# A change to a kernel

A Trainium2 kernel in raw Bass. Each change is traced through the code before it is run; then its result is given, and at the end why.

## The inputs

From the reference program:

~~~python
D_MODEL = 1024
BATCH = 1
SEQ = 256
DEPTH = 2
GRID_W = 64
CTX_LEN = 256
N_MIXERS = 2
N_MAMBA = (DEPTH + 1) // 2
N_HYENA = DEPTH // 2
DEEPNORM_ALPHA = (2 * DEPTH) ** 0.25
DEEPNORM_BETA = (8 * DEPTH) ** -0.25
LN_EPS = 1e-5
RMS_EPS = 1e-5
SSM_INNER = 2 * D_MODEL
SSM_HEAD_DIM = 64
SSM_HEADS = SSM_INNER // SSM_HEAD_DIM
SSM_GROUPS = 4
SSM_STATE = 128
SSM_CHUNK = 128
SSM_CONV = 3
SSM_CONV_DIM = SSM_INNER + 2 * SSM_GROUPS * SSM_STATE
SSM_IN_DIM = SSM_INNER + SSM_CONV_DIM + 2 * SSM_HEADS
HYENA_ORDER = 2
HYENA_SHORT = 3
HYENA_EMB = 33
HYENA_FF = 64
HYENA_INNER_MLPS = 2
HYENA_STEEP_DECAY = 0.3
HYENA_GENTLE_DECAY = 1.5
HYENA_TARGET = 1e-2
HYENA_NORM_EPS = 1e-6
PEER_HEADS = 8
PEER_NKEYS = 128
PEER_EXPERTS = PEER_NKEYS * PEER_NKEYS
PEER_DK = 256
PEER_TOPK = 16
PEER_BLOCK = 128
kernel_name = 'hybrid_ssd_hyena_peer_dit'
~~~

The reference program's inputs, by name, type and shape:

~~~text
x: float32 [1, 256, 1024]
c: float32 [1, 1024]
ctx: float32 [1, 256, 1024]
c_ctx: float32 [1024]
ada_w: float32 [2, 1024, 6144]
ada_b: float32 [2, 6144]
ln_g: float32 [2, 2, 1024]
ln_b: float32 [2, 2, 1024]
m_w_in: float32 [1, 1024, 5184]
m_conv_w: float32 [1, 3, 3, 3072]
m_conv_b: float32 [1, 3072]
m_a_log: float32 [1, 2, 32]
m_dt_bias: float32 [1, 2, 32]
m_d: float32 [1, 32]
m_norm_w: float32 [1, 2048]
m_w_out: float32 [1, 2048, 1024]
h_w_in: float32 [1, 1024, 3072]
h_conv_w: float32 [1, 3, 3072]
h_conv_b: float32 [1, 3072]
h_f_w1: float32 [1, 33, 64]
h_f_b1: float32 [1, 64]
h_f_w2: float32 [1, 2, 64, 64]
h_f_b2: float32 [1, 2, 64]
h_f_w3: float32 [1, 64, 4096]
h_freq: float32 [1, 64]
h_bias: float32 [1, 2, 1024]
h_w_out: float32 [1, 1024, 1024]
p_wq: float32 [2, 1024, 2048]
p_k1: float32 [2, 8, 128, 128]
p_k2: float32 [2, 8, 128, 128]
p_u: float32 [2, 16384, 1024]
p_v: float32 [2, 16384, 1024]
~~~

## The kernel

This version passes the check below. Parts that the changes do not touch are left out, as marked.

~~~python
import math
from contextlib import ExitStack
import concourse.bass as bass
from concourse import mybir
F32 = mybir.dt.float32
F32R = mybir.dt.float32r
U32 = mybir.dt.uint32
ACT = mybir.ActivationFunctionType
ALU = mybir.AluOpType
AX = mybir.AxisListType
P = 128
D = 1024
KD = D // P
T = 256
TT = T // P
GRID_W = 64
ROWS = T // GRID_W
DEPTH = 2
ALPHA = (2 * DEPTH) ** 0.25
EPS = 1e-5
INNER = 2 * D
HEADS = 32
HD = 64
GROUPS = 4
HPG = HEADS // GROUPS
GW = HPG * HD
XBC_CT = (INNER + 2 * GROUPS * P) // P
CTX_CT = XBC_CT - GROUPS
GATES = (2, 5)
PARTS = 6
# ... lines 31 to 40 stand in the diff
HY_FF = 64
HY_EMB = 33
PH = 8
NK = 128
TOPK = 16
NROW = 2 * PH
BLK = 256
RING = 4
HYENA_RING = 5
SPLIT = {"xbc": 0, "mout": XBC_CT}
HYENA_BLOCKS = (8, 9, 10, 11, 0, 1, 2, 3, 4, 5, 6, 7)
HYENA_DOTS = (2, 2, 2, 2, 3, 3, 3, 3, 3, 3, 3, 3)
PSTEPS = TT * PH
UNITS = PSTEPS * TOPK
PAIR = 2
UVR = 8
DIAG = 8
LOWEST = -3.0e38
V_CW, V_CB, V_NW = 0, 216, 240
V_HCW, V_HCB, V_HB, V_C, V_AB = 256, 328, 352, 368, 384
V_LAG = V_AB + DEPTH * ADA_TILES
V_COLS = V_LAG + TT
C_ID, C_LE, C_GE, C_LT, C_GT, C_ONE, C_IOTA = range(7)
H_FR, H_FI, H_BZ, H_C0, H_INV, H_WS, H_WD, H_W1 = 0, 512, 1024, 1280, 1536, 2560, 2688, 2816
H_COLS = 2944
FC_WS, FC_WD, FC_W1, FC_COLS = 1536, 1664, 1792, 1920
PIECES = 2 * ORDER
SPECTRA = ((0, 256, 0), (P, 256, 0), (1024, P, 1), (512 + P, 256, 1), (1280, P, 0))
(DC_F0, DC_F1, DC_F2, DC_B1, DC_B0, DC_B3, DC_IF2, DC_IF3, DC_IB2, DC_IB3, DC_TF2, DC_TB3) = range(12)
class BankPlan:
    def __init__(self):
        self.count = [0] * 8
        self.where = {}
    def use(self, key, bank):
        assert key not in self.where, key
        self.where[key] = (bank, self.count[bank], 0)
        self.count[bank] += 1
    def loop(self, rounds, uses):
        per = [sum(b == bank for _, b in uses) for bank in range(8)]
        seen = [0] * 8
# ... lines 81 to 110 left out
def build_in(nc, A, out, ctx):
# ... lines 112 to 122 left out
    lnb = sb(ctx, "ln_gain_bias", [P, 2, D])
    gate = [sb(ctx, f"gate{j}", [P, D]) for j in range(2)]
    s_col = sb(ctx, "silu_c_columns", [P, KD, 2])
    s_row = sb(ctx, "silu_c_row", [P, D])
    dotj = sb(ctx, "modulation_products", [P, D])
    ada = [sb(ctx, f"modulation_columns{l}", [P, PARTS, KD]) for l in range(DEPTH)]
    ada_c = sb(ctx, "context_modulation_columns", [P, 2, KD])
    lnt = sb(ctx, "layer_norm_tmp", [P, 2, 512])
    small = sb(ctx, "layer_norm_small", [P, TT, 24])
    banks = ctx.enter_context(nc.psum_tensor("bank", [P, 8, 512], F32))
    ps = [banks[:, b, :] for b in range(8)]
    ident = cst[:, C_ID, :]
    with ExitStack() as s:
        hT = sb(s, "mixer_input_T", [P, KD, 2 * T])
        bcT = sb(s, "BC_T", [P, 8, T])
        work = sb(s, "conv_work_or_state2", [P, 4096])
        btok = sb(s, "B_tokens", [P, 4, GROUPS * P])
        dtb = sb(s, "dt_bias", [2 * HEADS, 1])
        aneg = sb(s, "a_log_rows", [P, 2 * HEADS])
        dskip = sb(s, "d_skip_rows", [P, HEADS])
        dt_t = sb(s, "dt", [P, 4, 2 * HEADS])
        a_t = sb(s, "a", [P, 4, 2 * HEADS])
        dec = sb(s, "decays", [P, 12, HEADS])
        wst = sb(s, "state_weights", [P, 6, HEADS])
        ss = sb(s, "rms", [P, 24])
        with ExitStack() as x:
            xtok = sb(x, "x_tokens", [P, 4, INNER])
            with ExitStack() as q:
                hThi = sb(q, "mixer_input_T_hi", [P, KD, 2 * T], F32R)
                hTlo = sb(q, "mixer_input_T_lo", [P, KD, 2 * T], F32R)
                whi = [sb(q, f"weights_hi{j}", [P, KD, P], F32R) for j in range(2)]
                wlo = [sb(q, f"weights_lo{j}", [P, KD, P], F32R) for j in range(2)]
            with ExitStack() as q:
                aM = [sb(q, f"a_masked{j}", [P, HPG, P]) for j in range(2)]
                EM0 = [sb(q, f"decay_times_cb{j}", [P, HPG, P]) for j in range(2)]
                xw = [sb(q, f"x_weighted{j}", [P, INNER]) for j in range(2)]
                S1 = sb(q, "state_ctx", [P, 2, INNER])
        with ExitStack() as x:
            sb(x, "first_x_tokens", [P, 2, INNER])
            omhi = whi + [sb(x, f"out_weights_hi{j}", [P, KD, P], F32R) for j in range(2)]
            omlo = wlo + [sb(x, f"out_weights_lo{j}", [P, KD, P], F32R) for j in range(2)]
# ... lines 164 to 170 stand in the diff
    cbm = hT[:, 6:8, 0:P]
    front_rows = [w.rearrange("p (m c) -> p m c", m=2) for w in (
        xtok[:, 0, :], xtok[:, 3, :], btok[:, :, :].rearrange("p a b -> p (a b)"), xw[0][:, :], xw[1][:, :])]
    c_rows = [s_row[:, :], work[:, 3072:4096]]
    zs = [work[:, j * 512:(j + 1) * 512] for j in range(2)]
    diagonal0 = [work[:, (1 + j) * D:(2 + j) * D] for j in range(2)]
    ubuf = [work[:, j * 1536:j * 1536 + 512] for j in range(2)]
    cacc = [work[:, j * 1536 + 512:j * 1536 + 1024] for j in range(2)]
    xc = [work[:, j * 1536 + 1024:j * 1536 + 1536] for j in range(2)]
    fv = hT[0:HY_FF, 4, 0:8]
    fw1 = hT[0:HY_EMB, 4, 64:128]
    fw2 = hT[0:HY_FF, 4, 128:256].rearrange("p (j b) -> p j b", j=2)
    feat = hT[0:HY_EMB, 5, 0:T]
    hid = hT[0:HY_FF, 0:4, 0:T]
    S2 = work[:, :].rearrange("p (a b) -> p a b", a=2)
    yv = xtok[:, 0:2, :]
    uThi, uTlo = (x[:, :, :].rearrange("p a b -> p (a b)").rearrange("p (a b) -> p a b", a=16) for x in (hThi, hTlo))
    gate.append(sb(ctx, "gate2", [P, D]))
    with ExitStack() as s:
        uv = [sb(s, f"expert_rows{j}", [P, 2 * D]) for j in range(UVR)]
        tT = sb(s, "t_T", [P, KD, T])
        qT = [sb(s, f"q_T{j}", [P, 2, T]) for j in range(2)]
        kT = sb(s, "keys_T", [P, NROW, P])
        sc = sb(s, "scores", [P, TT, PH, 2, NK])
        left = sb(s, "scores_left", [P, 2, NK])
        topv = sb(s, "top_values", [P, 2, TOPK])
        topi = sb(s, "top_indices", [P, 2, TOPK], U32)
        topf = sb(s, "top_indices_f", [P, 2, TOPK])
        cand = sb(s, "candidates", [P, TOPK * TOPK])
        cand_left = sb(s, "candidates_left", [P, TOPK * TOPK])
        selv = sb(s, "selected_scores", [P, PSTEPS, TOPK])
        seli = sb(s, "selected_positions", [P, TOPK], U32)
        posr = sb(s, "position_parts", [P, 2, TOPK], U32)
        posf = sb(s, "position_parts_f", [P, 2, TOPK])
        pick = sb(s, "position_one_hot", [P, 2, TOPK, TOPK])
        pair = sb(s, "selected_pair", [P, 2, TOPK])
        chosen = sb(s, "chosen_experts", [P, PSTEPS, TOPK], U32)
        gexp = sb(s, "gate_exponentials", [P, PSTEPS, TOPK])
        gsum = sb(s, "gate_sums", [P, PSTEPS, 2])
# ... lines 210 to 323 left out
    for i, b in enumerate(HYENA_BLOCKS):
        plan.use(("hu", b), 6 + i % 2)
        if i in (4, 6, 9, 10):
            plan_vtok(*((0, 0), (0, 1), (1, 0), (1, 1))[(4, 6, 9, 10).index(i)])
        if i in (5, 6, 10, 11):
            plan_vs(*((0, 0), (0, 1), (1, 0), (1, 1))[(5, 6, 10, 11).index(i)])
        if i in (7, 8):
            plan_inv(0, i - 7)
        if i == 8:
            for h in range(2):
                plan.use(("gate", 1, 0, h), 2 + h)
    plan_inv(1, 0)
    plan_inv(1, 1)
    for h in range(2):
        plan.use(("gate", 1, 1, h), 4 + h)
    for j in range(4):
        plan.use(("hout", j), (6, 7, 0, 1)[j])
    plan_peer(1)
    weight_ring = Ring(wring, [sem(f"weight_block{s}_loaded") for s in range(RING)])
    hyena_ring = Ring(hring, [sem(f"hyena_weight_block{s}_loaded") for s in range(HYENA_RING)])
    def columns(name, b):
        return A[name][b].rearrange("p (k c) -> p k c", k=KD)
    def rows(name, b):
        return A[name][b].rearrange("p (k c) -> p k c", k=2)
    place = {}
    w_used = sem("weight_blocks_used")
    used = [0]
    def by_count():
        used[0] += 1
        return w_used, used[0]
    def by_bank(key):
        b, n = plan(key)
        return full[b], n + 1
    def stage(name, b0, aps, done, ring=weight_ring):
        for n, ap in enumerate(aps):
            place[name, b0 + n] = ring.add(ap, done(b0 + n))
    def split_done(name, n):
        return sem("weights_lo"), SPLIT[name] + 2 * (n + 1)
    ada_dots = [4 * FRONT_ROWS]
    def stage_ada(l, b0, b1, ring=weight_ring):
        for b in range(b0, b1):
            ada_dots[0] += 2
            place[f"ada{l}_rows", b] = ring.add(rows(f"ada_rows{l}", b), (sem("modulation_rows_used"), ada_dots[0]))
# ... lines 367 to 375 stand in the diff
        stage("z", b, [columns("m_in_blocks", b)], lambda n: by_bank(("z", n)))
        upto = 9 + sum(Z_DOTS[:b + 1]) // 2
        stage_ada(0, staged, upto)
# ... lines 379 to 387 stand in the diff
    for i, b in enumerate(HYENA_BLOCKS):
        stage("hin", b, [columns("h_in_blocks", b)], lambda n: by_bank(("hu", n)), hyena_ring)
        upto = 8 + (sum(HYENA_DOTS[:i + 1]) + 1) // 2
        stage_ada(1, staged, upto, hyena_ring)
        staged = upto
    stage("hout", 0, [rows("h_out_blocks", b) for b in range(4)], lambda n: by_bank(("hout", 3)), hyena_ring)
    stage(("wq", 1), 0, [columns("wq_blocks1", b) for b in range(8)], lambda n: by_bank(("q", 1, n) if n else ("q0", 1, 1)))
    uv_loaded = [sem(f"expert_rows{j}_loaded") for j in range(UVR)]
    phase = sem("phase_ended")
    def phase_end(eng, n):
        eng.drain().then_inc(phase, 1)
        eng.wait_ge(phase, 5 * n)
    def wait_read(eng, key, i=0):
        b, n = plan(key, i)
        eng.wait_ge(read[b], n + 1)
    def wait_full(eng, key, i=0):
        b, n = plan(key, i)
        eng.wait_ge(full[b], n + 1)
        return b
    def unit(l, s_, k):
        n = l * UNITS + s_ * TOPK + k
        return n, n % UVR, 16 * (n // UVR + 1)
    def half_block(name, q):
        ring, n = place[name, q // 2]
        w = ring.buffers[ring.slot(n)[0]]
        if name == "mout":
            return w[:, (q % 2) * D:(q % 2 + 1) * D].rearrange("p (k c) -> p k c", k=KD)
        return w[:, :].rearrange("p (k c) -> p k c", k=KD)[:, :, (q % 2) * P:(q % 2 + 1) * P]
    def block_in(eng, at):
        ring, n = at
        slot, loaded = ring.slot(n)
        eng.wait_ge(ring.loaded[slot], loaded)
        return ring.buffers[slot]
    def weights_lo(eng, tt, name, hi, lo, q):
        eng.wait_ge(sem("weights_hi"), SPLIT[name] + q + 1)
        j = q % len(hi)
        tt(lo[j][:, :, :], half_block(name, q), hi[j][:, :, :].bitcast(F32), ALU.subtract).then_inc(sem("weights_lo"), 1)
    def conv_tile(q):
        return CONV_TILES[q]
    def conv_tap(q, i, j):
# ... lines 428 to 431 left out
    def _(sp):
# ... lines 433 to 443 left out
        def ln_rows(l, j):
            sp.wait_ge(sem("layer_norms_done"), TT * (2 * l + j))
            sp.dma_start(lnb[:, 0, :], A["ln_g"][l, j].partition_broadcast(P)).then_inc(sem("ln_rows_in"), 16)
            sp.dma_start(lnb[:, 1, :], A["ln_b"][l, j].partition_broadcast(P)).then_inc(sem("ln_rows_in"), 16)
# ... lines 448 to 521 left out
    def _(pe):
# ... lines 523 to 552 left out
                last.then_inc(w_used, 1)
        last.then_inc(full[b], 1)
        def step_rows():
            pe.wait_ge(sem("dt_weights_lo"), 1)
            b = begin("dt_rows")
            for k in range(KD):
                for n, (lhs, rhs) in enumerate(((dthi, hThi), (dthi, hTlo), (dtlo, hThi))):
                    last = mm(ps[b][0:2 * HEADS, :], lhs[:, k, :], rhs[:, k, :], start=(k + n == 0), stop=(k == KD - 1 and n == 2))
            last.then_inc(full[b], 1)
        def step_columns():
            pe.wait_ge(sem("constants_in"), 16)
            wait_read(pe, "dt_rows")
            b = begin("dt")
            for t in range(4):
                last = nc.tensor.transpose(ps[b][:, t * 64:(t + 1) * 64], dtrow[:, t * P:(t + 1) * P], ident[0:2 * HEADS, 0:2 * HEADS])
            last.then_inc(full[b], 1)
        def decay_sums():
            pe.wait_ge(sem("a_ready"), 1)
            b = begin("decay")
            F, B = slice(0, HEADS), slice(HEADS, 2 * HEADS)
            for n, terms in enumerate([
                [(C_GT, 0, F), (C_ONE, 1, F)], [(C_GT, 1, F)], [(C_GT, 2, F)],
                [(C_LT, 1, B), (C_ONE, 0, B)], [(C_LT, 0, B)], [(C_LT, 3, B)],
                [(C_LE, 2, F)], [(C_LE, 3, F)], [(C_GE, 2, B)], [(C_GE, 3, B)], [(C_ONE, 2, F)], [(C_ONE, 3, B)],
            ]):
                for j, (m, c, h) in enumerate(terms):
                    last = mm(ps[b][:, n * HEADS:(n + 1) * HEADS], cst[:, m, :], a_t[:, c, h],
                              start=(j == 0), stop=(j == len(terms) - 1))
            last.then_inc(full[b], 1)
        for q in range(XBC_CT):
            pe.wait_ge(sem("weights_lo"), q + 1)
            b = begin(("xbc", q))
            c0 = 0 if q in CONV_WITH_CTX else T
            for k in range(KD):
                if q == 0:
                    pe.wait_ge(sem("mixer_input_lo"), k + 1)
                for n, (lhs, rhs) in enumerate(((whi, hThi), (whi, hTlo), (wlo, hThi))):
                    last = mm(ps[b][:, c0:2 * T], lhs[q % 2][:, k, :], rhs[:, k, c0:2 * T], start=(k + n == 0), stop=(k == KD - 1 and n == 2))
            last.then_inc(full[b], 1)
            if q == 0:
# ... lines 593 to 599 stand in the diff
                n = CONV_WITH_CTX.index(r)
                pe.wait_ge(sem("conv_silu"), r + 1)
                b = begin(("xT", n))
                for t in range(4):
                    last = nc.tensor.transpose(ps[b][:, t * P:(t + 1) * P], xc[n % 2][:, t * P:(t + 1) * P], ident)
                last.then_inc(full[b], 1)
        for d in range(2):
            chunks = (0, 1, 2) if d == 0 else (1, 0, 3)
            for n, c in enumerate(chunks):
                j = 3 * d + n
                if j:
                    pe.wait_ge(sem("x_weighted"), GROUPS + j)
                for g in range(GROUPS):
                    if j == 0:
                        pe.wait_ge(sem("x_weighted"), g + 1)
                    if n == 0:
                        b = begin(("S1", d, g))
                    elif n == 2:
                        b = begin(("S2", d, g))
                    else:
                        b = plan(("S1", d, g))[0]
                    last = mm(ps[b][:, :], btok[:, c, g * P:(g + 1) * P], weighed[j % 3][:, g * GW:(g + 1) * GW],
                              start=(n != 1), stop=(n != 0))
                    if n:
                        last.then_inc(full[b], 1)
                    elif g == GROUPS - 1:
                        last.then_inc(sem("x_weighted_first_used"), 1)
        def mix(i):
            c, g = divmod(i, GROUPS)
            pe.wait_ge(sem("x_dt"), 2 * i + 2)
            pe.wait_ge(sem("mixing_ready"), 2 * i + 2)
            b = begin(("ydiag", c, g))
            for h in range(HPG):
                for d in range(2):
                    last = mm(ps[b][:, h * HD:(h + 1) * HD], EM[i % 2][d][:, h, :], xdt[i % 2][d][:, h * HD:(h + 1) * HD],
                              start=(d == 0), stop=(d == 1))
            last.then_inc(full[b], 1)
        for i in range(2 * GROUPS):
            c, g = divmod(i, GROUPS)
            ct_ = bcT[:, 4 + g, c * P:(c + 1) * P]
# ... lines 640 to 680 left out
        for k in range(INNER // P):
            if k == 6:
                normed_transposes(3)
            elif k == 14:
# ... lines 685 to 687 left out
            for t in range(TT):
                for h in range(2):
                    b = begin(("mout", 2 * t + h)) if k == 0 else plan(("mout", 2 * t + h))[0]
                    for n, (lhs, rhs) in enumerate(((uThi, omhi), (uThi, omlo), (uTlo, omhi))):
# ... lines 692 to 731 left out
        def peer(l):
# ... lines 733 to 771 left out
            def filter_products(m, second, k):
# ... lines 773 to 780 left out
                elif not second and k == 14:
                    pe.wait_ge(sem("filter_squares"), m + 1)
                    b = begin(("hnorm", m))
                    for j, w in enumerate((FC_WS, FC_W1, FC_WD, FC_W1)):
                        last = mm(ps[b][:, :], fc[:, w:w + P], sqr[:, j, :], start=(j == 0), stop=(j == 3))
                    last.then_inc(full[b], 1)
                elif second and k in (1, 3, 7, 9, 11):
# ... lines 788 to 847 left out
        def signal_spectrum(o, h):
# ... lines 849 to 852 left out
            for n in (2 * h, 2 * h + 1):
                f = n % 2
                for part, col in enumerate((H_FR, H_FI)):
# ... lines 856 to 931 left out
    def _(act):
# ... lines 933 to 942 left out
            act.wait_ge(sem("sine_argument"), j + 1)
            f(hid[:, 0, :], hid[:, 3, :], ACT.Sin).then_inc(sem("sine"), 1)
        def gate_copy(l, j):
            for h in range(2):
                copy_out(("gate", l, j, h), gate[j + l * j][:, h * 512:(h + 1) * 512])
        def weights_hi(name, hi, q, used):
            j = len(hi)
            block_in(act, place[name, q // 2])
            if q >= j:
                used(q - j)
            f(hi[q % j][:, :, :], half_block(name, q), ACT.Copy).then_inc(sem("weights_hi"), 1)
        def xbc_used(q):
            wait_full(act, ("xbc", q))
        weights_hi("xbc", whi, 0, xbc_used)
        act.wait_ge(sem("dt_weights_in"), 16)
        f(dthi, wdt, ACT.Copy).then_inc(sem("dt_weights_hi"), 1)
        act.wait_ge(sem("tokens_in"), 16)
        act.wait_ge(sem("context_columns"), 3)
        for k in range(KD + 2):
            if k < KD:
                f(hT[:, k, 0:T], hT[:, k, 0:T], ACT.Identity, scale=ada_c[:, 1, k:k + 1], bias=ada_c[:, 0, k:k + 1]).then_inc(sem("context_modulated"), 1)
            if k >= 2:
                act.wait_ge(sem("context_modulated"), k - 1)
                act.wait_ge(sem("latent_modulated"), k - 1)
                f(hThi[:, k - 2, :], hT[:, k - 2, :], ACT.Copy).then_inc(sem("mixer_input_hi"), 1)
        weights_hi("xbc", whi, 1, xbc_used)
        def step_exponential():
            act.wait_ge(sem("scan_rows_in"), 32)
            f(aneg[:], aneg[:], ACT.Exp)
            wait_read(act, "dt")
            f(dtw[:, 1, :], dtw[:, 0, :], ACT.Abs).then_inc(sem("dt_abs"), 1)
            act.wait_ge(sem("dt_abs"), 1)
            f(dtw[:, 1, :], dtw[:, 1, :], ACT.Exp, scale=-1.0).then_inc(sem("dt_exp"), 1)
        for q in range(XBC_CT + 1):
            if q == 1:
                act.wait_ge(sem("dt_in"), 16)
                copy_out("dt_rows", dtrow, lambda b: b[0:2 * HEADS, :], ACT.Identity, bias=dtb[:, 0:1])
            elif q == 5:
                step_exponential()
# ... lines 982 to 988 stand in the diff
                c0 = 0 if q in CONV_WITH_CTX else T
                b = wait_full(act, ("xbc", q))
                if q >= 2:
                    act.wait_ge(sem("conv_done"), q - 1)
                    act.wait_ge(sem("conv_silu"), q - 1)
                f(ubuf[q % 2][:, c0:2 * T], ps[b][:, c0:2 * T], ACT.Copy)
                f(cacc[q % 2][:, c0:2 * T], ps[b][:, c0:2 * T], ACT.Identity, scale=conv_tap(q, 1, 1),
                  bias=vec[:, V_CB + ct:V_CB + ct + 1]).then_inc(read[b], 1)
                if q + 2 < XBC_CT:
                    weights_hi("xbc", whi, q + 2, xbc_used)
            r = q - 1
            if r >= 0:
                act.wait_ge(sem("conv_done"), r + 1)
                ct = conv_tile(r)
                if ct >= INNER // P:
                    last = f(bcT[:, ct - INNER // P, :], cacc[r % 2][:, T:2 * T], ACT.Silu)
                if r in CONV_WITH_CTX:
                    n = CONV_WITH_CTX.index(r)
                    if n >= 2:
                        wait_full(act, ("xT", n - 2))
                    last = f(xc[n % 2], cacc[r % 2], ACT.Silu)
                last.then_inc(sem("conv_silu"), 1)
            r = q - 2
            if r in CONV_WITH_CTX:
                n, ct = CONV_WITH_CTX.index(r), conv_tile(r)
                dst = btok[:, :, (ct - INNER // P) * P:(ct - INNER // P + 1) * P] if ct >= INNER // P else xtok[:, :, ct * P:(ct + 1) * P]
                copy_out(("xT", n), dst, lambda b: b[:, :].rearrange("p (t c) -> p t c", t=4))
        def mask_a(i, d):
            c, g = divmod(i, GROUPS)
            for h in range(HPG):
                hh = d * HEADS + g * HPG + h
                last = f(aM[d][:, h, :], cst[:, (C_LE, C_GE)[d], :], ACT.Copy, scale=a_t[:, 2 + c, hh:hh + 1])
            last.then_inc(sem("a_masked"), 1)
        def context_states(d):
            for g in range(GROUPS):
                copy_out(("S1", d, g), S1[:, d, g * GW:(g + 1) * GW])
        act.wait_ge(sem("a_ready"), 1)
        context_states(0)
        for d in range(2):
            mask_a(0, d)
        context_states(1)
        for i in range(2 * GROUPS):
            c, g = divmod(i, GROUPS)
            for d in range(2):
                if i >= 2:
                    wait_full(act, ("ydiag", *divmod(i - 2, GROUPS)))
                elif i == 1:
# ... lines 1036 to 1087 left out
        def peer(l):
            def copy_queries(r):
                if r == 2:
                    wait_full(act, ("sc0", l, 0))
                elif r > 2:
# ... lines 1093 to 1211 left out
    def _(dve):
        step = Chain(sem("vector_steps"))
        V = nc.vector
        tt, ts, stt = V.tensor_tensor, V.tensor_scalar, V.scalar_tensor_tensor
        def after(n):
            dve.wait_ge(step.sem, n)
# ... lines 1218 to 1220 left out
        def modulation_dot(l, m, row=0):
            b, half_ = divmod(m - ADA_FIRST[l], 2)
            if l == 0 and b < FRONT_ROWS:
                dve.wait_ge(sem(f"front_rows{b}_in"), 16)
                weights_ = front_rows[b][:, half_, :]
            else:
                weights_ = block_in(dve, place[f"ada{l}_rows", b])[:, half_ * D:(half_ + 1) * D]
            if ada_dots_done[0] < 2:
                dve.wait_ge(sem("silu_c_rows"), ada_dots_done[0] + 1)
            if ada_dots_done[0]:
                dve.wait_ge(sem("modulation_rows_used"), ada_dots_done[0])
            o = ada_c if row else ada[l]
            stt(dotj[:, :], weights_, 1.0, c_rows[row], ALU.mult, ALU.mult,
                accum_out=o[:, m // KD, m % KD:m % KD + 1]).then_inc(sem("modulation_rows_used"), 1)
            ada_dots_done[0] += 1
        def modulation_bias(l, part):
            dve.wait_ge(sem("modulation_rows_used"), ada_dots_done[0])
            o = V_AB + l * ADA_TILES + part * KD
            after(step(stt(ada[l][:, part, :], ada[l][:, part, :], 1.0 if part in (1, 4) else 0.0, vec[:, o:o + KD], ALU.add, ALU.add)))
        def gate_diagonal(l, j):
            dve.wait_ge(sem("modulation_rows_used"), ada_dots_done[0])
            diagonals = gdiag[:, :] if l else diagonal0[j]
            if l and j:
                wait_full(dve, ("gate", 1, 0, 1))
            tt(diagonals.rearrange("p (k c) -> p k c", k=KD), ident.unsqueeze(1).to_broadcast([P, KD, P]),
               ada[l][:, GATES[j], :].unsqueeze(2).to_broadcast([P, KD, P]), ALU.mult).then_inc(sem("gate_diagonals"), 1)
# ... lines 1247 to 1272 left out
        for m in (*range(KD, 2 * KD), KD - 2, KD - 1):
            for row in range(2):
                modulation_dot(0, m, row)
        o = V_AB + KD
        dve.wait_ge(sem("modulation_rows_used"), ada_dots_done[0])
        stt(ada_c[:, 1, :], ada_c[:, 1, :], 1.0, vec[:, o:o + KD], ALU.add, ALU.add).then_inc(sem("context_columns"), 1)
        n = step(stt(ada[0][:, 1, :], ada[0][:, 1, :], 1.0, vec[:, o:o + KD], ALU.add, ALU.add))
        b = wait_full(dve, "ada0")
        e = KD - 2
        both = ps[b][:, 0:2 * e].rearrange("p (k j) -> p k j", j=2)
        bias = vec[:, V_AB:V_AB + KD]
        tt(ada_c[:, 0, e:KD], ada_c[:, 0, e:KD], bias[:, e:KD], ALU.add).then_inc(sem("context_columns"), 1)
        tt(ada_c[:, 0, 0:e], both[:, :, 1], bias[:, 0:e], ALU.add).then_inc(sem("context_columns"), 1)
        n = step(tt(ada[0][:, 0, e:KD], ada[0][:, 0, e:KD], bias[:, e:KD], ALU.add))
        tt(ada[0][:, 0, 0:e], both[:, :, 0], bias[:, 0:e], ALU.add).then_inc(read[b], 1)
        weights_lo(dve, tt, "xbc", whi, wlo, 0)
        dve.wait_ge(sem("dt_weights_hi"), 1)
        tt(dtlo, wdt, dthi.bitcast(F32), ALU.subtract).then_inc(sem("dt_weights_lo"), 1)
        wait_read(dve, "ada0")
        after(n)
        dve.wait_ge(sem("tokens_in"), 16)
        for k in range(KD + 3):
            if k < KD:
                ts(hT[:, k, T:2 * T], hT[:, k, T:2 * T], ada[0][:, 1, k:k + 1], ada[0][:, 0, k:k + 1], ALU.mult, ALU.add).then_inc(sem("latent_modulated"), 1)
            if k >= 3:
                dve.wait_ge(sem("mixer_input_hi"), k - 2)
                tt(hTlo[:, k - 3, :], hT[:, k - 3, :], hThi[:, k - 3, :].bitcast(F32), ALU.subtract).then_inc(sem("mixer_input_lo"), 1)
        weights_lo(dve, tt, "xbc", whi, wlo, 1)
        def step_copy():
            b = wait_full(dve, "dt")
            V.tensor_copy(dtw[:, 0, :], ps[b][:, 0:256]).then_inc(read[b], 1)
        def step_plus_one():
            dve.wait_ge(sem("dt_exp"), 1)
            ts(dtw[:, 2, :], dtw[:, 1, :], 1.0, None, ALU.add).then_inc(sem("dt_plus_one"), 1)
            dve.wait_ge(sem("dt_plus_one"), 1)
            n = step(ts(dtw[:, 4, :], dtw[:, 2, :], -1.0, None, ALU.add))
            after(n)
            n = step(ts(dtw[:, 5, :], dtw[:, 4, :], 0.0, None, ALU.is_equal))
            after(n)
            step(tt(dtw[:, 4, :], dtw[:, 4, :], dtw[:, 5, :], ALU.add))
        def step_sizes():
# ... lines 1314 to 1322 stand in the diff
            n = step(stt(dtf, dtw[:, 0, :], 0.0, dtw[:, 3, :], ALU.max, ALU.add))
            after(n)
            stt(a_t[:, :, :], dt_t[:, :, :], -1.0, aneg[:].unsqueeze(1).to_broadcast([P, 4, 2 * HEADS]), ALU.mult, ALU.mult).then_inc(sem("a_ready"), 1)
        cols = ((DC_F0, 0, 0), (DC_F1, 1, 0), (DC_F2, 2, 0), (DC_B1, 1, 1), (DC_B0, 0, 1), (DC_B3, 3, 1))
        def state_weights():
            wait_read(dve, "decay")
            for j, (dc, c, d) in enumerate(cols):
                n = step(tt(wst[:, j, :], dec[:, dc, :], dt_t[:, c, d * HEADS:(d + 1) * HEADS], ALU.mult))
            after(n)
        def weigh_first(g):
            for n in (GROUPS + 4 * g + 2, GROUPS + 4 * g + 3):
                wait_read(dve, ("xT", n))
            x = slice(g * GW, (g + 1) * GW)
            tt(weighed[0][:, x].rearrange("p (h d) -> p h d", h=HPG), xtok[:, cols[0][1], x].rearrange("p (h d) -> p h d", h=HPG),
               bc(wst[:, 0, g * HPG:(g + 1) * HPG], HPG, HD), ALU.mult).then_inc(sem("x_weighted"), 1)
        def weigh(j):
            c = cols[j][1]
            if j == 1:
                wait_full(dve, ("xbc", XBC_CT - 1))
            elif j == 3:
                dve.wait_ge(sem("x_weighted_first_used"), 1)
            elif j == 4:
                wait_full(dve, ("S1", 0, GROUPS - 1))
            elif j == 5:
                wait_full(dve, ("S2", 0, GROUPS - 1))
            tt(weighed[j % 3].rearrange("p (h d) -> p h d", h=HEADS), xtok[:, c, :].rearrange("p (h d) -> p h d", h=HEADS),
               bc(wst[:, j, :], HEADS, HD), ALU.mult).then_inc(sem("x_weighted"), 1)
        for q in range(XBC_CT):
            u, acc = ubuf[q % 2], cacc[q % 2]
            if q == 3:
                step_copy()
            elif q == 6:
                step_plus_one()
            elif q == 14:
                state_weights()
            if q in WEIGH_FIRST:
                weigh_first(WEIGH_FIRST.index(q))
            if q == XBC_CT - 1:
                weigh(1)
# ... lines 1362 to 1367 stand in the diff
            ctx_taps = [(1, 0), (1, 2)] if q in CONV_WITH_CTX else []
            for i, j in [(1, 0), (1, 2), (0, 1), (2, 1), (0, 0), (0, 2), (2, 0), (2, 2)]:
                if ctx_taps:
                    _, jj = ctx_taps.pop(0)
                    o, s_ = (acc[:, 1:T], u[:, 0:T - 1]) if jj == 0 else (acc[:, 0:T - 1], u[:, 1:T])
                    if nx:
                        after(nx)
                    nx = step(stt(o, s_, conv_tap(q, 1, jj), o, ALU.mult, ALU.add))
                if (i, j) == (0, 0) and q + 2 < XBC_CT:
                    weights_lo(dve, tt, "xbc", whi, wlo, q + 2)
                di, dj = i - 1, j - 1
                r0, r1, c0, c1 = max(0, -di), ROWS - max(0, di), max(0, -dj), GRID_W - max(0, dj)
                o, s_ = ag[:, r0:r1, c0:c1], ug[:, r0 + di:r1 + di, c0 + dj:c1 + dj]
                if nl:
                    after(nl)
                last = stt(o, s_, conv_tap(q, i, j), o, ALU.mult, ALU.add)
                if (i, j) == (2, 2):
# ... lines 1385 to 1392 stand in the diff
                s2 = S2[:, d, g * GW:(g + 1) * GW]
                t_ = dec[:, (DC_TF2, DC_TB3)[d], g * HPG:(g + 1) * HPG]
                n = step(tt(s2.rearrange("p (h d) -> p h d", h=HPG), S1[:, d, g * GW:(g + 1) * GW].rearrange("p (h d) -> p h d", h=HPG),
                            bc(t_, HPG, HD), ALU.mult))
                b = wait_full(dve, ("S2", d, g))
                after(n)
                tt(s2, s2, ps[b][:, :], ALU.add).then_inc(read[b], 1)
        weigh(2)
        weigh(3)
        weigh(4)
        later_state(0, 0, 2)
        weigh(5)
        later_state(0, 2, GROUPS)
        later_state(1, 0, GROUPS)
        wait_full(dve, ("S1", 1, GROUPS - 1))
        wait_full(dve, ("S2", 1, GROUPS - 1))
        def heads(ap, n=HPG):
            return ap.rearrange("p (h d) -> p h d", h=n)
        def mixed(i):
            c, g = divmod(i, GROUPS)
            y, x = yv[:, c, g * GW:(g + 1) * GW], xtok[:, 2 + c, g * GW:(g + 1) * GW]
            b = wait_full(dve, ("ydiag", c, g))
            n = step(tt(heads(x), heads(x), bc(dskip[:, g * HPG:(g + 1) * HPG], HPG, HD), ALU.mult))
            tt(y, y, ps[b][:, :], ALU.add).then_inc(read[b], 1)
            after(n)
            wait_read(dve, ("ydiag", c, g))
            return step(tt(y, y, x, ALU.add))
        for i in range(2 * GROUPS):
            c, g = divmod(i, GROUPS)
            if i >= 2:
                wait_full(dve, ("ydiag", *divmod(i - 2, GROUPS)))
            for d in range(2):
                w = dt_t[:, 2 + c, d * HEADS + g * HPG:d * HEADS + (g + 1) * HPG]
                tt(heads(xdt[i % 2][d]), heads(xtok[:, 2 + c, g * GW:(g + 1) * GW]), bc(w, HPG, HD), ALU.mult).then_inc(sem("x_dt"), 1)
            b = wait_full(dve, ("cb", c, g))
            n = step(tt(cbm[:, 0, :], ps[b][:, 0:P], cst[:, C_LE, :], ALU.mult))
            tt(cbm[:, 1, :], ps[b][:, 0:P], cst[:, C_GE, :], ALU.mult).then_inc(read[b], 1)
            after(n)
            wait_read(dve, ("cb", c, g))
            for d in range(2):
# ... lines 1433 to 1445 left out
            modulation_dot(0, 2 * KD + i)
# ... lines 1447 to 1450 left out
        modulation_bias(0, 2)
# ... lines 1452 to 1454 left out
        def normalize(g):
            dve.wait_ge(sem("rms_root"), g + 1)
            after(step(V.reciprocal(ss[:, 2 * g:2 * g + 2], ss[:, 16 + 2 * g:18 + 2 * g])))
# ... lines 1458 to 1469 left out
        for j in range(8):
# ... lines 1471 to 1476 left out
            for m in range(3 * KD + sum(Z_DOTS[:j]), 3 * KD + sum(Z_DOTS[:j + 1])):
                modulation_dot(0, m)
                if m % KD == KD - 1:
                    modulation_bias(0, m // KD)
# ... lines 1481 to 1483 left out
                normed_lo(g - 1)
            if j % 2 and j < 6:
                sine_argument(j // 2)
            if j == 1:
                gate_diagonal(0, 0)
            if j == 6:
                for k in range(4):
                    weights_lo(dve, tt, "mout", omhi, omlo, k)
        rms_mean(3)
        normed_lo(2)
        normalize(3)
        def ln_stats(l, j, t, keys):
            if t == 0:
                dve.wait_ge(sem("ln_rows_in"), 32 * (2 * l + j + 1))
                if l + j == 0:
                    dve.wait_ge(sem("x_in"), 16)
                for h in range(2):
                    wait_read(dve, ("gate", l, j, h))
            gates = gate[j + l * j]
            for h in range(2):
                b = wait_full(dve, keys[2 * t + h])
                tt(lnt[:, h, :], ps[b][:, :], gates[:, h * 512:(h + 1) * 512], ALU.mult).then_inc(read[b], 1)
            for h in range(2):
                wait_read(dve, keys[2 * t + h])
                x = xres[:, t, h * 512:(h + 1) * 512]
                n = step(stt(x, x, ALPHA, lnt[:, h, :], ALU.mult, ALU.add))
                after(n)
                n = step(V.bn_stats(small[:, t, 6 * h:6 * h + 6], x))
            after(n)
            n = step(V.bn_aggr(small[:, t, 12:14], small[:, t, 0:12]))
            after(n)
            ts(small[:, t, 14:15], small[:, t, 13:14], EPS, None, ALU.add).then_inc(sem("ln_variance"), 1)
        def ln_finish(l, j, t):
            n = step(stt(xres[:, t, :], xres[:, t, :], small[:, t, 12:13], lnb[:, 0, :], ALU.subtract, ALU.mult))
            dve.wait_ge(sem("ln_root"), TT * (2 * l + j) + t + 1)
            m = step(V.reciprocal(small[:, t, 16:17], small[:, t, 15:16]))
            after(m)
            stt(xres[:, t, :], xres[:, t, :], small[:, t, 16:17], lnb[:, 1, :], ALU.mult, ALU.add).then_inc(sem("layer_norms_done"), 1)
        for k in range(4, INNER // P):
# ... lines 1523 to 1537 stand in the diff
        def peer(l, keys):
            modulate_tile(("tT", l), tT, l, 1, 0)
            def best(val, idx, src, rest, second):
                if not second:
                    n = step(V.max(val[:, 0:8], src))
                    after(n)
                    step(V.max_index(idx[:, 0:8], val[:, 0:8], src))
                    n = step(V.match_replace(rest, val[:, 0:8], src, LOWEST))
                else:
                    n = step(V.max(val[:, 8:16], rest))
                    after(n)
                    n = step(V.max_index(idx[:, 8:16], val[:, 8:16], rest))
                return n
            def choose(s_, piece):
                t, r = divmod(s_, PH)
                if piece == 0:
                    wait_read(dve, ("sc", l, r) if r else ("sc0", l, t))
                if piece < 4:
                    a = piece % 2
                    n = best(topv[:, a, :], topi[:, a, :], sc[:, t, r, a, :], left[:, a, :], piece >= 2)
                    after(n)
                elif piece == 4:
                    n = step(V.tensor_copy(topf[:, :, :], topi[:, :, :]))
                    shape = [P, TOPK, TOPK]
                    n = step(tt(cand[:, :].rearrange("p (a b) -> p a b", a=TOPK), topv[:, 0, :].unsqueeze(2).to_broadcast(shape),
                                topv[:, 1, :].unsqueeze(1).to_broadcast(shape), ALU.add))
                    after(n)
                elif piece == 5:
                    after(best(selv[:, s_, :], seli[:, :], cand[:, :], cand_left[:, :], False))
                    after(best(selv[:, s_, :], seli[:, :], cand[:, :], cand_left[:, :], True))
                elif piece == 6:
                    step(ts(posr[:, 0, :], seli[:, :], 4, None, ALU.logical_shift_right))
                    n = step(ts(posr[:, 1, :], seli[:, :], 15, None, ALU.bitwise_and))
                    n0 = step(V.tensor_copy(gsum[:, s_, 1:2], selv[:, s_, 0:1]))
                    after(n)
                    n = step(V.tensor_copy(posf[:, :, :], posr[:, :, :]))
                    after(n0)
                    ts(selv[:, s_, :], selv[:, s_, :], gsum[:, s_, 1:2], None, ALU.subtract).then_inc(sem("gate_shifted"), 1)
                    after(n)
                    n = step(tt(pick[:, :, :, :].rearrange("p n k a -> p (n k) a"), cst[:, C_IOTA, 0:TOPK].unsqueeze(1).to_broadcast([P, 2 * TOPK, TOPK]),
                                bc(posf[:, :, :].rearrange("p a k -> p (a k)"), 2 * TOPK, TOPK), ALU.is_equal))
                    after(n)
                else:
# ... lines 1581 to 1583 left out
                    n = step(V.tensor_reduce(pair[:, :, :], pick[:, :, :, :], AX.X, ALU.add))
# ... lines 1585 to 1587 left out
            def gates_of(s_):
                dve.wait_ge(sem("gate_exp"), l * PSTEPS + s_ + 1)
                n = step(V.reciprocal(gsum[:, s_, 1:2], gsum[:, s_, 0:1]))
# ... lines 1591 to 1613 left out
            def filter_reciprocal(m):
                dve.wait_ge(sem("norm_root"), m + 1)
                after(step(V.reciprocal(rsn, rsn)))
# ... lines 1617 to 1620 left out
            def filters(m, second, k):
                if not second and k in (6, 10):
                    filter_sides(m, (k - 6) // 4)
                elif second and k == 0:
                    filter_norm(m)
                elif second and k == 4:
# ... lines 1627 to 1638 left out
            for s_ in range(PSTEPS):
# ... lines 1640 to 1646 left out
                for k in range(0, TOPK, PAIR):
# ... lines 1648 to 1658 left out
                    elif s_ == 0 and n >= 6:
                        for piece in range(2):
                            choose(2, 2 * (n - 6) + piece)
                    elif 0 < s_ < PH and n < 4:
                        choose(s_ + 1, 4 + n)
                    elif 0 < s_ < PH - 1:
                        choose(s_ + 2, n - 4)
                    elif s_ == PH - 1:
                        for piece in range(2):
                            choose(s_ + 2, 2 * (n - 4) + piece)
                    elif s_ >= PH and s_ + 2 < PSTEPS:
# ... lines 1670 to 1683 left out
        for part in range(2):
            modulation_bias(1, part)
# ... lines 1686 to 1691 left out
        def hyena_block(i):
# ... lines 1693 to 1703 left out
            for _ in range(HYENA_DOTS[i]):
                modulation_dot(1, dots1[0])
# ... lines 1706 to 1741 left out
        for i in range(6):
            hyena_block(i)
            if i == 4:
                modulation_bias(1, 2)
                gate_diagonal(1, 0)
# ... lines 1747 to 1760 left out
        for part in range(3, PARTS):
            modulation_bias(1, part)
        gate_diagonal(1, 1)
# ... lines 1764 to 1859 left out
~~~

## The check

Each version is built for the chip and then run in the instruction-level simulator with its race detector on. The run must end, and the outputs must be finite and agree with the reference within bounds. A version can fail by a data race, a semaphore race, a deadlock, NaN or inf, wrong values, a read of memory that it has not written, or a refusal by the build. The simulator fills memory that was never written with NaN and refuses most reads of bytes that still belong to an earlier tile.

## Change 1, to the kernel above

~~~diff
--- before.py
+++ after.py
@@ -31,10 +31,10 @@
 ADA_FIRST = (KD - 2, 0)
 ADA_TILES = PARTS * KD
 FRONT_ROWS = 5
-Z_DOTS = (4, 2, 2, 2, 2, 2, 2, 0)
+Z_DOTS = (4, 2, 4, 2, 4, 2, 4, 2)
 CONV_TILES = (16, 17, 18, 19, 0, 1, 2, 3, 4, 5, 6, 7, 20, 21, 8, 9, 10, 11, 12, 13, 14, 15, 22, 23)
 CONV_WITH_CTX = tuple(q for q, ct in enumerate(CONV_TILES) if ct < CTX_CT)
-CONV_DOTS = (1, 2, 3, 4, 5, 6, 7, 10, 15, 17)
+CONV_DOTS = (1, 1, 2, 3, 4, 5, 6, 7)
 WEIGH_FIRST = (16, 18, 20, 23)
 ORDER = 2
 HY_EPS = 1e-6
@@ -164,7 +164,7 @@
     wdt = xtok[:, 1, 0:KD * 2 * HEADS].rearrange("p (k c) -> p k c", k=KD)
     dtrow = xtok[0:2 * HEADS, 1, KD * 2 * HEADS:KD * 2 * HEADS + 2 * T]
     dthi, dtlo = (omhi[2][:, :, c:c + 2 * HEADS] for c in (0, 2 * HEADS))
-    dtw = xtok[:, 2, 512:2048].rearrange("p (n c) -> p n c", n=6)
+    dtw = lnb[:, :, :].rearrange("p a b -> p (a b)")[:, 0:1536].rearrange("p (n c) -> p n c", n=6)
     weighed = [lnb[:, :, :].rearrange("p a b -> p (a b)"), xw[0][:, :], xw[1][:, :]]
     EM = [EM0, [btok[:, 2 * d:2 * d + 2, :].rearrange("p a b -> p (a b)").rearrange("p (h b) -> p h b", h=HPG) for d in range(2)]]
     xdt = [[xw[j][:, d * GW:(d + 1) * GW] for d in range(2)] for j in range(2)]
@@ -367,9 +367,8 @@
     stage("ada0", 0, [columns("ada_shift", b) for b in range(3)], lambda n: by_bank("ada0") if n == 2 else by_count())
     for n in range(XBC_CT // 2):
         stage("xbc", n, [columns("m_in_blocks", INNER // BLK + CONV_TILES[2 * n] // 2)], lambda n: split_done("xbc", n))
-        if n in (1, 2, 3, 4, 8):
-            b = (1, 2, 3, 4, 8).index(n)
-            stage_ada(1, b, b + 1)
+        if 1 <= n < 5:
+            stage_ada(1, n - 1, n)
     stage_ada(0, 5, 9)
     staged = 9
     for b in range(8):
@@ -379,9 +378,7 @@
         staged = upto
     for b in range(8):
         stage("mout", b, [rows("m_out_blocks", b)], lambda n: split_done("mout", n))
-        if 1 <= b < 5:
-            stage_ada(0, 16 + b, 17 + b)
-        elif b >= 5:
+        if b >= 4:
             stage_ada(1, b, b + 1)
     stage(("wq", 0), 0, [columns("wq_blocks0", b) for b in range(8)], lambda n: by_bank(("q", 0, n) if n else ("q0", 0, 1)))
     staged = 8
@@ -593,7 +590,7 @@
                 step_rows()
             elif q == 2:
                 step_columns()
-            elif q == 10:
+            elif q == 12:
                 decay_sums()
             r = q - 2
             if r in CONV_WITH_CTX:
@@ -982,7 +979,7 @@
             elif q == 8:
                 act.wait_ge(sem("dt_plus_one"), 1)
                 f(dtw[:, 3, :], dtw[:, 2, :], ACT.Ln).then_inc(sem("dt_log"), 1)
-            elif q == 11:
+            elif q == 13:
                 copy_out("decay", dec[:, :, :].rearrange("p a b -> p (a b)"), lambda b: b[:, 0:12 * HEADS], ACT.Exp)
             if q < XBC_CT:
                 ct = conv_tile(q)
@@ -1314,9 +1311,10 @@
             dve.wait_ge(sem("dt_log"), 1)
             n = step(tt(dtw[:, 3, :], dtw[:, 3, :], dtw[:, 5, :], ALU.add))
             after(n)
-            n = step(tt(dtw[:, 3, :], dtw[:, 3, :], dtw[:, 1, :], ALU.mult))
-            n = step(V.reciprocal(dtw[:, 4, :], dtw[:, 4, :]))
-            after(n)
+            after(step(tt(dtw[:, 3, :], dtw[:, 3, :], dtw[:, 1, :], ALU.mult)))
+        def step_reciprocal():
+            after(step(V.reciprocal(dtw[:, 4, :], dtw[:, 4, :])))
+        def step_weights():
             n = step(tt(dtw[:, 3, :], dtw[:, 3, :], dtw[:, 4, :], ALU.mult))
             after(n)
             dtf = dt_t[:, :, :].rearrange("p a b -> p (a b)")
@@ -1362,6 +1360,10 @@
             wait_read(dve, ("xbc", q))
             if q == 8:
                 step_sizes()
+            elif q == 9:
+                step_reciprocal()
+            elif q == 10:
+                step_weights()
             ug = u[:, T:2 * T].rearrange("p (r c) -> p r c", r=ROWS)
             ag = acc[:, T:2 * T].rearrange("p (r c) -> p r c", r=ROWS)
             nl = nx = 0
@@ -1385,8 +1387,9 @@
                     last.then_inc(sem("conv_done"), 1)
                 else:
                     nl = step(last)
-            if q in CONV_DOTS:
-                modulation_dot(1, CONV_DOTS.index(q))
+            for m, at_tile in enumerate(CONV_DOTS):
+                if at_tile == q:
+                    modulation_dot(1, m)
         def later_state(d, g0, g1):
             for g in range(g0, g1):
                 wait_read(dve, ("S1", d, g))
@@ -1523,15 +1526,10 @@
             if k == 8:
                 normed_lo(3)
             weights_lo(dve, tt, "mout", omhi, omlo, k)
-            if k < 12:
-                modulation_dot(0, 5 * KD + k - 4)
-            else:
-                if k == 12:
-                    modulation_bias(0, 5)
-                    gate_diagonal(0, 1)
-                modulation_dot(1, k - 2)
-        for m in (14, 15):
-            modulation_dot(1, m)
+            if k == 6:
+                gate_diagonal(0, 1)
+            if k >= 8:
+                modulation_dot(1, k)
         ln_stats(0, 0, 0, [("mout", j) for j in range(4)])
         ln_finish(0, 0, 0)
         phase_end(dve, 1)
~~~

### Trace

1. The diff, in order.
 - `Z_DOTS` sums to 24 instead of 16.
 - `CONV_DOTS` has 8 entries instead of 10, and tile 1 now appears twice.
 - `dtw` moves from `xtok[:, 2, 512:2048]` to columns 0:1536 of `lnb`.
 - Staging in the conv phase: `stage_ada(1, n-1, n)` for n = 1..4.
 - Staging in the mout phase: `stage_ada(1, b, b+1)` for b = 4..7, and no layer-0 blocks there.
 - `decay_sums` moves from PE q 10 to 12, and its ACT copy from q 11 to 13.
 - `step_sizes` is split over DVE q 8, 9 and 10.
 - The conv dots are issued by a loop over `CONV_DOTS`.
 - The mout loop has no layer-0 dots and no `modulation_bias(0, 5)`. It has `gate_diagonal(0, 1)` at k = 6 and `modulation_dot(1, k)` for k ≥ 8.

2. Is every dot still computed once? Layer 0 starts at `ADA_FIRST[0]` = 6.
 - The front does m = 6..15, and the loop `modulation_dot(0, 2 * KD + i)` does 16..23.
 - The z loop does 24..47: prefix sums 4, 6, 10, 12, 16, 18, 22, 24. That ends at `ADA_TILES` = 48.
 - Layer 1 does 0..7 in the conv loop and 8..15 at k = 8..15. Parts 0 and 1, whose bias is added after the first peer, are complete.

3. Is the bias of part 5 lost? The z loop has `if m % KD == KD - 1: modulation_bias(0, m // KD)`. It fires at m = 31 (j = 2), 39 (j = 4) and 47 (j = 7). Part 5 is therefore biased at j = 7, and the bias is waited for by `after(step(...))`, before k = 6 reads `ada[0][:, GATES[1], :]`. This closes.

4. `stage_ada` records a release count in staging order, starting at 20, so DVE must run its dots in that order.
 - Staging: layer 1 blocks 0..3, layer 0 blocks 5..8, layer 0 blocks 9..20 (`upto` = 11, 12, 14, 15, 17, 18, 20, 21), layer 1 blocks 4..7.
 - Dots: layer 1 m 0..7, layer 0 m 16..23, layer 0 m 24..47, layer 1 m 8..15. The pairs match one for one.
 - First: layer 1 block 0 is released at 22, after both dots of q = 1. Last: layer 1 block 7 at 20 + 8 + 8 + 24 + 8 = 68, after k = 15.
 - `staged = 8` for the Hyena blocks still fits.

5. Can the four-slot ring lock in the conv phase? Counting from the ada0 blocks at 0..2: xbc0 = 3, xbc1 = 4, L1_0 = 5, xbc2 = 6, L1_1 = 7, xbc3 = 8, L1_2 = 9, xbc4 = 10, L1_3 = 11, xbc5 = 12, and so on. Entry e needs e − 4 released.
 - Entry 7 needs xbc0 (before the loop) and is wanted at q = 2.
 - Entry 9 needs L1_0 (q = 1), wanted at q = 4.
 - Entry 11 needs L1_1 (m = 3, q = 3), wanted at q = 6.
 - Entry 13 (xbc6) needs L1_2 (q = 5), wanted at q = 10.
 - Entry 15 (xbc8) needs L1_3 (q = 7), wanted at q = 14.
 - Entry 18 (xbc11) needs xbc7, released by lo(15) at q = 13, wanted at q = 20. No cycle.

6. The z phase: z0 = 23, A9 = 24, A10 = 25, z1 = 26, A11 = 27, z2 = 28, A12 = 29, A13 = 30, z3 = 31, A14 = 32, z4 = 33, A15 = 34, A16 = 35, z5 = 36, A17 = 37, z6 = 38, A18 = 39, A19 = 40, z7 = 41, A20 = 42, mout0 = 43, mout1 = 44.
 - z2 needs A9 (dots of j = 0), z4 needs A12 (j = 2), z6 needs A15 (j = 4), z7 needs A17 (m = 40, 41 at j = 5). From z2 on, each z block waits for dots two trips back.
 - mout0 needs A18 and mout1 needs A19: m 42..45, the dots of j = 6. DVE issues them before `weights_lo(... "mout" ...)` in the same trip. A20 needs z6 full; the earlier layout needed z6 full for mout1 as well.
 - Where ACT issues the mout `weights_hi` among its z work is left out. If it came before ACT's share of z6, and DVE needed that share before its j = 6 dots, there would be a cycle. The printed lines show none.

7. The mout phase: mout2 = 45 (needs z7), mout3 = 46 (needs A20, j = 7), mout4 = 47, L1_4 = 48, mout5 = 49, L1_5 = 50, mout6 = 51, L1_6 = 52, mout7 = 53, L1_7 = 54.
 - L1_4 needs mout1 (lo of k = 3), wanted at k = 8.
 - mout5 needs mout2 (k = 5), wanted at k = 10. L1_5 needs mout3 (k = 7), wanted at k = 10.
 - mout6 needs mout4 (k = 9) and L1_6 needs L1_4 (k = 9), both wanted at 12.
 - mout7 and L1_7 need k = 11, wanted at 14. No cycle.

8. `dtw` in `lnb`: who else uses those bytes? `weighed[0]` is the whole of `lnb`, first written by `weigh_first` at q = 16. The last `dtw` reads are in `step_weights` at q = 10, and `after(n)` waits for the `stt` that reads slots 0 and 3. ACT's final access is the Ln at q = 8, covered by `dt_log`. Slot 0 is first written by `step_copy`, and slots 1 to 5 are each written before they are read. The LN rows that land in `lnb` must already follow the `weighed[0]` use, which is later than `dtw`. Their first issue is in lines left out. The shape 1536 = 6 × 256 fits 2048.

9. Split of the step chain: is any same-engine read stale? The Trainium skill's Vector page says the drain does not make same-engine reads safe, so waits are needed. The `dtw[3]` multiply is waited for, as is the reciprocal of `dtw[4]`. The slot 4 and slot 5 writes of q = 6 precede them on the monotone `vector_steps` chain. `a_ready` rises at DVE q = 10.

10. `decay_sums` at PE q = 12 waits for `a_ready`, which DVE issues before lo(12), itself needed by PE tile 12. ACT q = 13 waits for the decay bank, filled after PE's tile 12, and PE needs nothing of ACT's q = 13 for that. DVE q = 14 `wait_read(dve, "decay")` follows. No loop. Its bank and order in `plan` are left out; a later user of that bank between q = 10 and 12 would wait on a read not yet possible. That stays open.

11. `gate_diagonal(0, 1)` at k = 6 writes `work[:, 2048:3072]`. `zs` is 0:1024 and `diagonal0[0]` is 1024:2048, so neither overlaps. `S2[:, 1]` was last needed by mixing, whose `ydiag` banks DVE has consumed in `mixed`. PE sees the semaphore rise earlier, which is harmless.

12. The two dots at q = 1 share `dotj`; the second waits for `modulation_rows_used` ≥ 21, so the overwrite is ordered.

13. Weighing: dots, biases, release counts and the printed ring order agree. The riskiest new access is `dtw` in `lnb`, closed by the `after(n)` following the `dtf` `stt`. What remains is a deadlock through the unseen decay bank order or ACT's order around z6. The forecast is a pass.

Verdict before the run: it passes the check (chance of passing: 77 in 100).

### Result

The version passed the check. It also gave the right result on a Trainium2 chip.

## Why change 1 passed

A near version failed with a data race:

~~~text
RaceCondition: Single-core race (core 0)
READ(x_tokens) without proper synchronization with prior op WRITE(x_tokens) which is Activation instruction #83, but this READ is only synchronized with Activation instructions through #80.
Prior Instruction I-6971 : ACT Activation wait:S[bank6_full]>=5 out=[dt.float32@x_tokens_set+512:[[8192, 128], [2048, 4], [1, 128]]] in=[dt.float32@bank_set+3072:[[4096, 128], [1, 512]], 0, 1, 0] func=ActivationFunctionType.Copy  update:S[bank6_read]++1
[cut]
~~~

From that version to this one:

~~~diff
--- before.py
+++ after.py
@@ -165,5 +165,5 @@
     dtrow = xtok[0:2 * HEADS, 1, KD * 2 * HEADS:KD * 2 * HEADS + 2 * T]
     dthi, dtlo = (omhi[2][:, :, c:c + 2 * HEADS] for c in (0, 2 * HEADS))
-    dtw = xtok[:, 2, 512:2048].rearrange("p (n c) -> p n c", n=6)
+    dtw = lnb[:, :, :].rearrange("p a b -> p (a b)")[:, 0:1536].rearrange("p (n c) -> p n c", n=6)
     weighed = [lnb[:, :, :].rearrange("p a b -> p (a b)"), xw[0][:, :], xw[1][:, :]]
     EM = [EM0, [btok[:, 2 * d:2 * d + 2, :].rearrange("p a b -> p (a b)").rearrange("p (h b) -> p h b", h=HPG) for d in range(2)]]
~~~

The place most likely to break is the scratch `dtw`. `step_weights` now runs at DVE `q == 10`, and PE reaches its `a_ready` wait only in `decay_sums` at `q == 12`.

In the near version `dtw` still began at `xtok[:, 2, 512:2048]`. The message names an ACT Copy out of bank 6 into `x_tokens_set+512`, four rows of 128 columns. That is `copy_out(("xT", n), ...)` for channel tile 4, which is conv tile 8, issued at ACT `q` 10. It covers columns 512 to 639 of every token row, and in row 2 these are the first half of slot 0. The racing read is likely the `dtf` `stt` of `dtw[:, 0, :]`; the message does not name it. Nothing printed orders the two.

In the kernel before the change `step_sizes` did all of this at `q == 8`, and PE ran `decay_sums` with its `a_ready` wait at `q == 10`, ahead of tile 8's transposes. ACT's copy therefore followed the reads.

Here `dtw` is `lnb[...][:, 0:1536]`, which the x-token copies never touch. The next printed writer, `weigh_first`, starts at `q` 16 on DVE, after the last `after(n)` of `step_weights` has waited for the `dtf` `stt`, which reads slots 0 and 3. DVE's `state_weights` waits on the decay copy, which follows `a_ready`. The rule comes from the code and the message: between two engines, a write needs a wait that follows the earlier read.

The trace in hindsight. Step 8 decided it: it named the moved `dtw` and found no other printed user of `lnb` before `q` 16. It credits `after(n)` with waiting for the `stt` that reads slots 0 and 3: "`after(n)` waits for the `stt` that reads slots 0 and 3". That is true of the second `after(n)` in `step_weights`, whose `n` is the `dtf` `stt`; the first one waits for the slot 3 product. 

No step traced the old place, where ACT's copy at `q` 10 would meet `step_weights`. The pass settles the doubts on left-out lines: ACT's order near z6 in step 6, the first LN row load in step 8, and the decay bank order in step 10.

To carry over. When scratch borrowed from a larger buffer is read later, or a wait such as `a_ready` is moved later, list the buffer's real writers over the new lifetime and find the wait that orders each.
